# A change to a kernel

A Trainium2 kernel in raw Bass. Each change is traced through the code before it is run; then its result is given, and at the end why.

## The inputs

From the reference program:

~~~python
D_MODEL = 1024
BATCH = 1
SEQ = 256
DEPTH = 2
GRID_W = 64
CTX_LEN = 256
RMS_EPS = 1e-6
ROPE_BASE = 10000.0
FNET_GROUPS = 4
FNET_GROUP_DIM = 64
FNET_WIDTH = FNET_GROUPS * FNET_GROUP_DIM
NA_HEADS = 12
NA_HEAD_DIM = 64
NA_WIDTH = NA_HEADS * NA_HEAD_DIM
NA_KH = 8
NA_KW = 16
NA_KEYW = 2 * NA_KW
NA_NCB = GRID_W // NA_KW
AB_IN = FNET_WIDTH + 3 * NA_WIDTH
AB_OUT = FNET_WIDTH + NA_WIDTH
RET_HEADS = 4
RET_DK = D_MODEL // RET_HEADS
RET_DV = 2 * RET_DK
RET_QK = RET_HEADS * RET_DK
RET_V = RET_HEADS * RET_DV
RET_IN = 2 * RET_QK + 2 * RET_V
RET_CHUNK = 128
N_EXPERTS = 16
N_GROUPS = 4
EXPERTS_PER_GROUP = N_EXPERTS // N_GROUPS
TOP_K = 2
D_EXPERT = D_MODEL // 2
DEPTH_2 = 1
EPS = 1e-6
ATTN_GROUPS = ((128, 1), (512, 4), (2048, 16))
N_GROUPS_2 = 3
HEADS_PER_GROUP = 8
HEAD_DIM = 64
ATTN_WIDTH = HEADS_PER_GROUP * HEAD_DIM
N_ATTN_HEADS = N_GROUPS_2 * HEADS_PER_GROUP
ATTN_QKV_COLS = N_GROUPS_2 * 3 * ATTN_WIDTH
NUM_BUCKETS = 32
REL_MAX_DISTANCE = 1024
def setup_inputs(seed=0):
    out = dict(first_inputs(seed))
    for name, value in second_inputs(seed + 1).items():
        if name != "x":
            out[name + "_2"] = value
    return out
def setup_inputs(seed=0):
    import zlib
    import numpy as np
    out = dict(_drawn_inputs(seed))
    spreads = {}
    factors = {'na_rpb': 8.0,
     'norm_w_2': 3.946,
     'q_norm_w_2': 8.0,
     'k_norm_w_2': 8.0,
     'rel_bias_2': 3.478,
     'lb_fwd_2': 3.077,
     'lb_bwd_2': 3.207,
     'hg_norm_w_2': 8.0}
    for name, (base, spread) in spreads.items():
        noise = np.random.default_rng([zlib.crc32(name.encode()), seed]).standard_normal(out[name].shape)
        drawn = base * np.exp(spread * noise) if base else spread * noise
        out[name] = jnp.asarray(drawn.astype(out[name].dtype))
    for name, factor in factors.items():
        out[name] = (out[name] * factor).astype(out[name].dtype)
    return out
~~~

## The kernel

This version passes the check below. Parts that the changes do not touch are left out, as marked.

~~~python
from contextlib import ExitStack
import numpy as np
import concourse.bass as bass
from concourse import mybir
F32 = mybir.dt.float32
BF16 = mybir.dt.bfloat16
F32R = mybir.dt.float32r
I32 = mybir.dt.int32
U32 = mybir.dt.uint32
ALU = mybir.AluOpType
ACT = mybir.ActivationFunctionType
AX = mybir.AxisListType
P = 128
D = 1024
KT = D // P
# ... lines 16 to 30 left out
EXPERTS = 16
# ... lines 32 to 64 left out
    at, out = 0, {}
# ... lines 66 to 69 left out
CST, CST_N = columns(("ident", P), ("ones", P), ("ones64", P), ("flip", P), ("flip64", P), ("tri", P), ("iota", P), ("tie", 16), ("tok", 8), ("row1", 16), ("fold", 16))
# ... lines 71 to 83 left out
def constants():
    f = np.float32
    i128 = np.arange(P)
    cst = np.zeros((P, CST_N), f)
# ... lines 88 to 95 left out
    cst[:, CST["tok"]] = np.stack([np.tile(i128[:, None], (1, 4)), np.tile(np.arange(4)[None], (P, 1))], -1).reshape(P, 8)
# ... lines 97 to 132 left out
    for g, (window, dil) in enumerate(GROUPS):
# ... lines 134 to 138 left out
    return dict(cst=cst, ca=ca, cb=cb, cc=cc, sel=sel.reshape(EXPERTS, EXPERTS * P))
def build(nc, w_all, h0, smalls, rpb, cst_d, ca_d, cb_d, cc_d, sel_d, toep_d, xtok_d, y_d, out_d):
    ctx = ExitStack()
    with ctx:
        def sb(name, cols):
            return ctx.enter_context(nc.sbuf_tensor(name, [P, cols], F32))
        def sem(name):
            return ctx.enter_context(nc.semaphore(name))
        ps = ctx.enter_context(nc.psum_tensor("ps", [P, 8, 512], F32))
        with nc.sbuf_tensor("ring", [P, SLOTS * BLK], F32) as ring:
            pass
        ring_r = ctx.enter_context(nc.sbuf_tensor("ring_r", [P, SLOTS * BLK], F32R))
        with nc.sbuf_tensor("hT", [P, KT * T], F32) as hT_:
# ... lines 152 to 154 left out
        with nc.sbuf_tensor("XT", [P, KT * T], F32) as XT_:
            pass
        XT = XT_[:, :].rearrange("p (k t) -> p k t", k=KT)
        XT_lo = ctx.enter_context(nc.sbuf_tensor("XT_lo", [P, KT * T], F32R))[:, :].rearrange("p (k t) -> p k t", k=KT)
        cst = sb("cst", CST_N)
# ... lines 160 to 169 left out
        with nc.sbuf_tensor("arena", [P, 30400], F32) as arena:
            pass
        with nc.sbuf_tensor("arena_r", [P, 30400], F32R) as arena_r:
            pass
        with nc.sbuf_tensor("below_lo", [P, 6144], F32), nc.sbuf_tensor("last_lo", [P, 4096], F32R) as last_lo:
            pass
        with nc.sbuf_tensor("reto_xs", [P, 4096], F32R) as reto_xs, nc.sbuf_tensor("below_g", [P, 10240], F32), \
                nc.sbuf_tensor("reto_los", [P, 4096], F32R) as reto_los:
# ... lines 178 to 184 left out
        def area(at, cols):
            assert at + cols <= 30400
            return arena[:, at:at + cols]
# ... lines 188 to 190 left out
        ident = cst[:, CST["ident"]]
        ones = cst[:, CST["ones"]]
        ones64 = cst[:, CST["ones64"]]
        flip, flip64 = cst[:, CST["flip"]], cst[:, CST["flip64"]]
# ... lines 195 to 217 left out
        gated = area(13312, 1024).rearrange("p (b t) -> p b t", b=2)
        hid = area(16384, 2048).rearrange("p (m t) -> p m t", m=4)
        sel = area(18432, 2048).rearrange("p (e m) -> p e m", e=EXPERTS)
# ... lines 221 to 226 stand in the diff
        ey = area(12288, 2048).rearrange("p (b c) -> p b c", b=2)
        ehT_hi, ehT_lo = (area_r(at, 512).rearrange("p (k s) -> p k s", k=4) for at in (0, 512))
        cg = area(0, 8192).rearrange("p (w t c) -> p w t c", w=2, t=4)
# ... lines 230 to 276 left out
        probs2 = [[area(at, 768) for at in pair] for pair in ((26112, 29184), (27648, 28416), (12288, 13056))]
# ... lines 278 to 283 left out
        tok_row = ctx.enter_context(nc.sbuf_tensor("tok_row", [P, 8], I32))
# ... lines 285 to 308 left out
        xt_mm, xt_ev, x_st, sel_rdy, pos_mm, full_rdy, slots_rdy, ix_mm, ix_rdy = map(sem, (
            "xt_mm", "xt_ev", "x_st", "sel_rdy", "pos_mm", "full_rdy", "slots_rdy", "ix_mm", "ix_rdy"))
        f_x, f_xa, f_xd, f_u1, f_u3, f_s, f_h, f_ht, f_he, f_d, f_ya, f_hh, f_cmb, f_cT = map(sem, (
            "f_x", "f_xa", "f_xd", "f_u1", "f_u3", "f_s", "f_h", "f_ht", "f_he", "f_d", "f_ya", "f_hh", "f_cmb", "f_cT"))
        f_c = sem("f_c")
        hi_rdy, lo_rdy, split_used, mr_mm, mr_ev, mt_mm, mt_ev = map(sem, (
            "hi_rdy", "lo_rdy", "split_used", "mr_mm", "mr_ev", "mt_mm", "mt_ev"))
        xg_ld, y_st = ([[sem(f"{n}{i}{j}") for j in range(2)] for i in range(2)] for n in ("xg_ld", "y_st"))
        c_ld = [sem(f"c_ld{i}") for i in range(3)]
# ... lines 318 to 336 left out
        NORM_COLS = [(0, T), (0, T), (0, T), (SEQ, T), (SEQ, T)]
        ROUTER_K = [(0, 2, 4, 6, 1, 3, 5, 7), range(KT)]
        def squares_of(i):
            if i == 1:
# ... lines 341 to 348 stand in the diff
        def na_q(seg, q):
            return slice(seg * SEQ + q * P, seg * SEQ + (q + 1) * P)
        def half(h):
            return slice(HD * (h % 2), HD * (h % 2) + HD)
# ... lines 353 to 474 left out
        def split_signal(n, q):
            return (lo_rdy if q < 3 else w_free[n % SLOTS]), 1
        block = ctx.enter_context(nc.Block())
        @block.sync
        def _(sp):
# ... lines 480 to 482 left out
            sp.dma_start(cst[:, :], cst_d).then_inc(ld_cst, 16)
            for j in range(SLOTS):
                sp.dma_start(slot(j), w_all[j]).then_inc(w_full[j], 16)
            holds = {B_MOE0 + 1: (x_st, 64), B_ADA3 + 2: (y_st[0][1], 128), B_RET: (f_cmb, 3), B_IB + 1: (y_st[1][1], 128), B_Z1: (f_cmb, 6)}
# ... lines 487 to 504 left out
        @block.gpsimd
        def _(pool):
            def gather(layer):
# ... lines 508 to 514 stand in the diff
                        pool.wait_ge(f_x, EXPERTS * layer + e - 1)
                    pool.indirect_dma_start(xg[:, e % 2], None, xtok_d, bass.IndirectOffsetOnAxis(
                        ap=slot_tok[:, e:e + 1].bitcast(U32), axis=0)).then_inc(xg_ld[layer][e % 2], 16)
                for j in range(2):
                    pool.wait_ge(y_st[layer][j], 128)
                for t, (landed, _) in enumerate(tile_ld(layer)):
                    for w in range(2):
                        pool.indirect_dma_start(cg[:, w, t], None, y_d, bass.IndirectOffsetOnAxis(
                            ap=tok_row[:, 4 * w + t:4 * w + t + 1].bitcast(U32), axis=0)).then_inc(landed, 16)
# ... lines 524 to 538 left out
            for i, (hp, q) in enumerate(AT_PAIRS):
# ... lines 540 to 546 left out
        def _(pe):
            def arrive(n):
                pe.wait_ge(w_full[n % SLOTS], 16 * (n // SLOTS + 1))
            def chain(out, pairs):
                for i, (a, b) in enumerate(pairs):
                    last = nc.tensor.matmul(out, a, b, start=(i == 0), stop=(i == len(pairs) - 1))
                return last
# ... lines 554 to 556 left out
            def warm(bank, n):
                some = cst[:, 0:256].bitcast(BF16)
                for _ in range(n):
                    nc.tensor.matmul(ps[:, bank, :], some[:, 0:P], some, start=True, stop=True)
# ... lines 561 to 571 left out
            def mod_cols_of(a, bank, after=1):
# ... lines 573 to 576 left out
                for c in range(4):
                    last = nc.tensor.matmul(ps[:, bank, at + 2 * c:at + 2 * c + 2], rows_of(a)[:, c // 2, c % 2 * P:(c % 2 + 1) * P],
                                            cst[:, CST["fold"]][:, 0:2], start=True, stop=True)
# ... lines 580 to 582 left out
            def three_terms(out, a_hi, a_lo, b_hi, b_lo, first, final):
                for i, (a, b) in enumerate(((a_hi, b_hi), (a_lo, b_hi), (a_hi, b_lo))):
                    last = nc.tensor.matmul(out, a, b, start=(first and i == 0), stop=(final and i == 2))
                return last
            def norm_sum(i, k, first=0, weight=ones, bank=7):
                a, b = NORM_COLS[i]
                pe.wait_ge(nm_sq, KT * i + k + 1)
                last = nc.tensor.matmul(ps[:, bank, 0:b - a], weight, squares_of(i)[:, k], start=(k == first), stop=(k == KT - 1))
                if k == KT - 1:
                    last.then_inc(nm_ms, 1)
            def norm_after(layer, k):
                if layer == 0:
                    norm_sum(2, k)
                else:
                    norm_sum(4, k, weight=sum_w[:, k:k + 1].broadcast_to([P, P]))
# ... lines 598 to 612 left out
            def router(layer):
# ... lines 614 to 617 left out
                for i, k in enumerate(ROUTER_K[layer]):
# ... lines 619 to 632 left out
                for tt in tts:
                    last = nc.tensor.matmul(ps[:, 6, tt * 16:tt * 16 + 16], rt_cols[:, tt * P:(tt + 1) * P],
                                            cst[:, CST["fold"]], start=True, stop=True)
# ... lines 636 to 646 left out
                nt = len(tts)
                chosen = rt[:, 704:704 + 16 * nt]
                nc.tensor.matmul(ps[:, 5, 0:16 * nt], cst[:, CST["tri"]], chosen, start=True, stop=False, skip_group_check=True)
                for j in range(1, nt):
                    nc.tensor.matmul(ps[:, 5, 16 * j:16 * nt], ones, chosen[:, 0:16 * (nt - j)], start=False, stop=(j == nt - 1),
                                     skip_group_check=True)
                chain(ps[:, 5, 64:80], [(ones, chosen[:, 16 * j:16 * j + 16]) for j in tts]).then_inc(pos_mm, 1)
# ... lines 654 to 673 left out
            def routed(layer):
                for s_, n in ((up1, 64), (up3, 64), (hid_rdy, 2), (dn_free, 2), (dn_mm, 128), (gT_mm, 1), (gb_mm, 16)):
                    pe.sem_inc(s_, n)
# ... lines 677 to 688 stand in the diff
                        pe.wait_ge(lo_rdy, e * 9 + (9 * c + 3 * n + q + 1))
                    else:
                        pe.wait_ge(w_free[(base + n) % SLOTS], e + ((base + n) // SLOTS + 1))
                def quarter(e, j, n, q, to, ks, cols, first, final, done=None):
                    quarter_wait(e, n, q)
                    for i, k in enumerate(ks):
                        for m, (x, w) in enumerate(((x_hi, w_hi), (x_lo, w_hi), (x_hi, w_lo))):
# ... lines 696 to 706 stand in the diff
                    last.then_inc(f_x, 1)
                def turn_hidden(j, c2):
                    for k in (2 * c2, 2 * c2 + 1):
                        last = nc.tensor.transpose(ps[:, 4, k * P:(k + 1) * P], eh[:, j, k * P:(k + 1) * P], ident)
                    last.then_inc(f_ht, 1)
                def turn(e, j, first, last_e, half_e):
                    some = not (first and j == 0)
                    pe.wait_ge(f_xa, e + (c + 1))
                    pe.wait_ge(f_xd, e + (c + 1))
# ... lines 716 to 721 left out
                    for q in range(4):
# ... lines 723 to 725 left out
                        if q == 2:
                            pe.wait_ge(f_h, e * 2 + (2 * c + 1))
                            if some:
# ... lines 729 to 735 stand in the diff
                    if some:
                        pe.wait_ge(f_ya, e + c)
                    for k in range(4):
# ... lines 739 to 744 left out
                                               k == 0, k == 3)
                            if k == 3:
                                last.then_inc(f_d, 1)
# ... lines 748 to 755 stand in the diff
                with pe.Fori(1, EXPERTS // 2 - 1) as i:
                    for j in range(2):
                        turn(i * 2 + j, j, False, False, i)
# ... lines 759 to 763 left out
                else:
                    pe.wait_ge(f_ya, 2 * EXPERTS)
                    warm(3, 40)
                for m in range(KT):
                    if m >= 2:
                        pe.wait_ge(f_cT, (KT - 1) * layer + m - 1)
                    for t in range(nt):
# ... lines 771 to 780 left out
                else:
                    warm(3, 16)
            def dense(layer):
                for s_, n in ((f_x, 16), (f_u1, 16), (f_u3, 32), (f_ht, 32), (f_d, 32), (ix_mm, 2), (f_c, 8),
# ... lines 785 to 795 left out
            def experts(layer):
# ... lines 797 to 809 left out
                with pe.Fori(0, EXPERTS) as e:
                    for m in range(4):
                        pe.wait_ge(hid_rdy, e * 4 + (u0 + m + 1))
                        for j, wj, done in ((0, w1, up1), (1, w3, up3)):
                            if m == 0:
                                arrive_e(e, base + j)
                            chain(ps[:, 2 * (m % 2) + j, 0:n],
# ... lines 817 to 821 left out
                    for m in range(8):
                        pe.wait_ge(dn_free, e * 8 + (d0 + m + 1))
                        chain(ps[:, 4 + m % 2, 0:n],
# ... lines 825 to 835 left out
            warm(3, 6)
# ... lines 837 to 854 left out
            for b in range(1, 5):
# ... lines 856 to 863 left out
                if b >= 3:
                    each, first = (4, 14) if b == 3 else (2, 16)
# ... lines 866 to 1000 left out
            for h in range(RET_H):
# ... lines 1002 to 1014 left out
                chain(ps[:, 4, 0:SEQ], [(ones, sqR[:, m]) for m in range(4)]).then_inc(rn_mm, 1)
# ... lines 1016 to 1076 left out
            def gla_scores(h):
                if h >= 2:
                    pe.wait_ge(pt_rdy, h - 1)
                A, B = h % 2, 2 + h % 2
                def part(c, n, at, width, keys, queries, bank=A):
# ... lines 1082 to 1095 left out
                for j in range(2):
                    for d in range(2):
                        pair = slice(64 * j, 64 * j + 64)
# ... lines 1099 to 1251 left out
        def _(act):
# ... lines 1253 to 1274 left out
            def norm_hi(i, k, seg, n, to, both=False):
                act.wait_ge(mod_ready, i + 2)
                act.wait_ge(nm_tmp, NORM_AT[i] + n + 1)
                part = XT[:, k, seg * SEQ:(seg + 1) * SEQ]
                for dst in (to[:, k], part)[:2 if both else 1]:
                    last = nc.scalar.activation(dst, part, ACT.Identity, scale=gains[:, i, k, seg:seg + 1],
                                                bias=modc[:, i // 2, 24 * (i % 2) + k, seg:seg + 1])
                last.then_inc(nm_x, 1)
            def norm_out(i):
                a, b = NORM_COLS[i]
                act.wait_ge(mod_ready, i + 2)
                for n, k in enumerate(ROUTER_K[i // 2]):
                    act.wait_ge(nm_tmp, NORM_AT[i] + n + 1)
                    for seg in range(1) if i == 1 and k % 2 else range(a // SEQ, 2):
                        part = XT[:, k, seg * SEQ:(seg + 1) * SEQ]
                        last = nc.scalar.activation(part, part, ACT.Identity, scale=gains[:, i, k, seg:seg + 1],
                                                    bias=modc[:, i // 2, 24 * (i % 2) + k, seg:seg + 1])
                    last.then_inc(nm_x, 1)
            def router(layer):
                nt = 4 if layer == 0 else 2
                table(ACT.Sigmoid)
                act.wait_ge(rt_mm, 2 * layer + 1)
                nc.scalar.activation(rt_cols[:, 0:nt * P], ps[:, 0, 0:nt * P], ACT.Copy).then_inc(rt_sig, 1)
                for tt in range(nt):
                    act.wait_ge(xt_mm, 4 * layer + tt + 1)
                    nc.scalar.activation(xtok[:, tt], ps[:, 1 + 2 * (tt % 2):3 + 2 * (tt % 2), :].rearrange("p b c -> p (b c)"),
                                         ACT.Copy).then_inc(xt_ev, 1)
                    if tt == 0:
                        act.wait_ge(rt_mm, 2 * layer + 2)
                        nc.scalar.activation(rt[:, 64:64 + 16 * nt], ps[:, 6, 0:16 * nt], ACT.Sigmoid).then_inc(rt_sig, 1)
                    act.wait_ge(xt_ev, 4 * layer + tt + 1)
                    act.dma_start(xtok_d[tt * P:(tt + 1) * P], xtok[:, tt]).then_inc(x_st, 16)
# ... lines 1307 to 1315 left out
            def routed(layer):
# ... lines 1317 to 1320 left out
                def copy_rows(e, j):
                    act.wait_ge(f_x, e + (c + 1))
                    nc.scalar.activation(x_hi[:, j], ps[:, 0:2, :].rearrange("p b (k s) -> p (b k) s", k=4), ACT.Copy).then_inc(f_xa, 1)
                def split(e, n, qs):
                    b = base + n
                    for q in qs:
                        if q == 0:
                            act.wait_ge(w_full[b % SLOTS], e * 16 + 16 * (b // SLOTS + 1))
                        if (n, q) == (1, 3):
                            act.wait_ge(f_u1, e + (c + 1))
                        elif n == 2 and q % 2:
                            act.wait_ge(f_u3, e * 2 + (2 * c + 1 + q // 2))
                        elif q < 3:
                            act.wait_ge(split_used, e * 8 + (8 * c + (1, 4, 7)[n] + (q // 2 if n == 2 else q)))
                        elif layer or not isinstance(e, int) or e:
                            act.wait_ge(f_d, e * 2 + 2 * c)
                        nc.scalar.activation(w_hi[:, q], slot(b, "p (q c) -> p q c", q=4)[:, q], ACT.Copy).then_inc(hi_rdy, 1)
# ... lines 1338 to 1340 left out
                                         ps[:, 4, c2 * 256:c2 * 256 + 256].rearrange("p (k s) -> p k s", k=2),
                                         ACT.Copy).then_inc(f_hh, 1)
                def turn(e, j, first, last_e, half_e):
                    split(e, 1, range(4))
                    act.wait_ge(f_u1, e + (c + 1))
                    nc.scalar.activation(es[:, j], ps[:, 2, :], ACT.Silu).then_inc(f_s, 1)
                    split(e, 2, (0, 1, 2))
                    hidden_hi(e, 0)
                    split(e, 2, (3,))
                    hidden_hi(e, 1)
                    if not last_e:
                        copy_rows(e + 1, 1 - j)
                        split(e + 1, 0, range(4))
                    act.wait_ge(f_d, e * 2 + (2 * c + 2))
                    if not first:
                        act.wait_ge(y_st[layer][j], half_e * 16)
# ... lines 1357 to 1359 left out
                split(0, 0, range(4))
# ... lines 1361 to 1378 left out
            def dense(layer):
                for s_, n in ((f_xa, 16), (f_s, 16), (f_ya, 16), (f_hh, 32), (hi_rdy, 192), (y_st[layer][1], 128)):
                    act.sem_inc(s_, n)
                nt = 4 if layer == 0 else 2
                act.wait_ge(gT_mm, layer + 1)
                nc.scalar.activation(gateT[0:EXPERTS, 0:nt * P], ps[0:EXPERTS, 1, 0:nt * P], ACT.Copy).then_inc(gT_ev, 1)
                for e in range(EXPERTS):
                    act.wait_ge(gb_mm, EXPERTS * layer + e + 1)
                    nc.scalar.activation(Gt[:, e, 0:nt * P], ps[:, 2 + e % 4, 0:nt * P], ACT.Copy).then_inc(gb_ev, 1)
# ... lines 1388 to 1730 left out
        def _(dve):
            steps = [0]
            def link(ins):
                steps[0] += 1
                ins.then_inc(dve_step, 1)
                dve.wait_ge(dve_step, steps[0])
            def mods_out(a, bank, at=0):
                dve.wait_ge(mt_mm, 12 if a == 10 else a + 1)
                layer, m = a // 12, 4 * (MOD_ORDER[a] if a < 4 else a % 12)
                nc.vector.tensor_tensor(modc[:, layer, m:m + 4], ps[:, bank, at:at + 8].rearrange("p (m s) -> p m s", s=2),
                                        sm[:, SM["ada_b"]][:, 48 * layer + m:48 * layer + m + 4].unsqueeze(2).broadcast_to([P, 4, 2]),
                                        ALU.add).then_inc(mt_ev, 1)
                if a in (1, 3):
                    dve.wait_ge(mt_ev, a + 1)
                    half_k = slice(m - 8, m - 4)
                    nc.vector.scalar_tensor_tensor(
                        gains[:, 0, half_k], modc[:, 0, m:m + 4], 1.0,
                        sm[:, SM["norm_g"]][:, half_k].unsqueeze(2).broadcast_to([P, 4, 2]), ALU.add, ALU.mult
                    ).then_inc(mod_ready, 1)
                elif a % 6 == 3:
                    dve.wait_ge(mt_ev, a + 1)
                    n = a // 6
                    nc.vector.scalar_tensor_tensor(
                        gains[:, n], modc[:, layer, m - 4:m + 4], 1.0,
                        sm[:, SM["norm_g"]][:, KT * n:KT * (n + 1)].unsqueeze(2).broadcast_to([P, KT, 2]), ALU.add, ALU.mult
                    ).then_inc(mod_ready, 1)
            def norm(i):
# ... lines 1758 to 1765 left out
                for n, k in enumerate(ROUTER_K[i // 2] if i else range(KT)):
# ... lines 1767 to 1776 left out
            def z_split(*ps_):
                for p in ps_:
                    dve.wait_ge(dw_hi, DW_Z + p + 1)
                    nc.vector.tensor_tensor(z_part(p, ring_r), z_part(p, ring), as_f32(z_hi(p)), ALU.subtract).then_inc(dw_lo, 1)
# ... lines 1781 to 1793 left out
            def rank(src, out, q):
                bj = src.unsqueeze(2).broadcast_to([P, q, 4, 4])
                bi = src.unsqueeze(3).broadcast_to([P, q, 4, 4])
                gt = rt[:, 192:192 + 16 * q].rearrange("p (q i j) -> p q i j", q=q, i=4)
                eq = rt[:, 448:448 + 16 * q].rearrange("p (q i j) -> p q i j", q=q, i=4)
                tie = cst[:, CST["tie"]].unsqueeze(1).broadcast_to([P, q, 16])
                nc.vector.tensor_tensor(gt, bj, bi, ALU.is_gt)
                link(nc.vector.tensor_tensor(eq, bj, bi, ALU.is_equal))
# ... lines 1802 to 1804 left out
                link(nc.vector.tensor_reduce(out, eq, AX.X, ALU.add))
            def router(layer):
                nt = 4 if layer == 0 else 2
                q = 4 * nt
                scores = rt[:, 64:64 + 16 * nt]
                biased = rt[:, 128:128 + 16 * nt]
                rk = rt[:, 704:704 + 4 * q]
                gs, grk, den = rt[:, 768:768 + q], rt[:, 800:800 + q], rt[:, 832:832 + nt]
                val = rt[:, 896:896 + 4 * q]
                v3 = lambda x: x.rearrange("p (q j) -> p q j", j=4)
                dve.wait_ge(rt_sig, 2 * layer + 2)
                link(nc.vector.tensor_tensor(biased.rearrange("p (t e) -> p t e", t=nt), scores.rearrange("p (t e) -> p t e", t=nt),
                                             sm[:, SM["router_b"]].unsqueeze(1).broadcast_to([P, nt, 16]), ALU.add))
                rank(v3(biased), v3(rk), q)
                link(nc.vector.tensor_scalar(rk, rk, 1.5, None, ALU.is_lt))
                link(nc.vector.tensor_tensor(val, rk, biased, ALU.mult))
                link(nc.vector.tensor_reduce(gs, v3(val), AX.X, ALU.add))
                rank(v3(gs), v3(grk), nt)
                link(nc.vector.tensor_scalar(grk, grk, 0.5, None, ALU.is_lt))
                nc.vector.tensor_tensor(v3(rk), v3(rk), grk.unsqueeze(2).broadcast_to([P, q, 4]), ALU.mult).then_inc(sel_rdy, 1)
                dve.wait_ge(sel_rdy, layer + 1)
                link(nc.vector.tensor_tensor(val, rk, scores, ALU.mult))
                link(nc.vector.tensor_reduce(den, val.rearrange("p (t e) -> p t e", t=nt), AX.X, ALU.add))
                link(nc.vector.reciprocal(den, den))
                nc.vector.tensor_tensor(rt[:, 0:16 * nt].rearrange("p (t e) -> p t e", t=nt), val.rearrange("p (t e) -> p t e", t=nt),
                                        den.unsqueeze(2).broadcast_to([P, nt, 16]), ALU.mult).then_inc(gate_ready, 1)
                dve.wait_ge(pos_mm, layer + 1)
                link(nc.vector.tensor_reduce(rt2[:, 448:449], ps[:, 5, 64:80], AX.X, ALU.max))
# ... lines 1833 to 1836 left out
            def routed(layer):
# ... lines 1838 to 1840 left out
                nt = 4 if layer == 0 else 2
                c = EXPERTS * layer
                te = lambda x: x.rearrange("p (t e) -> p t e", t=nt)
                n16 = 16 * nt
                chosen, gates = rt[:, 704:704 + n16], rt[:, 0:n16]
                at, val, top = rt2[:, 0:n16], rt2[:, 64:64 + n16], rt2[:, 128:128 + n16]
                tmp, tmp2 = rt2[:, 192:192 + n16], rt2[:, 256:256 + n16]
                rmax, rsum, gmax, gmin = (rt2[:, 320 + 8 * j:320 + 8 * j + nt] for j in range(4))
                link(nc.vector.scalar_tensor_tensor(at, ps[:, 5, 0:n16], 1.0, chosen, ALU.add, ALU.mult))
                link(nc.vector.tensor_scalar(at, at, -1.0, None, ALU.add))
                def hot(t, a, b):
                    shape = [P, b - a, P]
                    return nc.vector.tensor_tensor(slots[:, t, a:b], cst[:, CST["iota"]].unsqueeze(1).broadcast_to(shape),
                                                   at[:, 16 * t + a:16 * t + b].unsqueeze(2).broadcast_to(shape), ALU.is_equal)
# ... lines 1855 to 1884 stand in the diff
                    dve.wait_ge(f_xa, e + (c + 1))
                    nc.vector.tensor_tensor(x_lo[:, j], ps[:, 0:2, :].rearrange("p b (k s) -> p (b k) s", k=4),
                                            as_f32(x_hi[:, j]), ALU.subtract).then_inc(f_xd, 1)
                def split(e, n, qs):
                    for q in qs:
                        dve.wait_ge(hi_rdy, e * 12 + (q0 + 4 * n + q + 1))
                        nc.vector.tensor_tensor(w_lo[:, q], slot(base + n, "p (q c) -> p q c", q=4)[:, q], as_f32(w_hi[:, q]),
                                                ALU.subtract).then_inc(*split_signal(base + n, q))
# ... lines 1893 to 1897 left out
                    nc.vector.tensor_tensor(eh[:, j, cols], es[:, j, cols], ps[:, (1, 3)[c2], 0:256], ALU.mult).then_inc(f_h, 1)
                def hidden_lo(e, c2):
                    dve.wait_ge(f_hh, e * 2 + (2 * c + 1 + c2))
                    nc.vector.tensor_tensor(ehT_lo[:, 2 * c2:2 * c2 + 2],
# ... lines 1902 to 1919 stand in the diff
                with dve.Fori(1, EXPERTS // 2 - 1) as i:
                    for j in range(2):
                        turn(i * 2 + j, j, False, False, i)
# ... lines 1923 to 1928 left out
                for t, (landed, before) in enumerate(tile_ld(layer)):
                    dve.wait_ge(landed, before + 32)
                    link(nc.vector.tensor_scalar(cg[:, 0, t], cg[:, 0, t], gmax[:, t:t + 1], None, ALU.mult))
                    nc.vector.scalar_tensor_tensor(cg[:, 0, t], cg[:, 1, t], gmin[:, t:t + 1], cg[:, 0, t], ALU.mult,
                                                   ALU.add).then_inc(f_cmb, 1)
                t0 = 0 if layer == 0 else SEQ
                for m in range(KT):
                    dve.wait_ge(f_c, KT * layer + m + 1)
                    for seg in range(t0 // SEQ, 2):
                        part = hT[:, m, seg * SEQ:(seg + 1) * SEQ]
                        last = nc.vector.scalar_tensor_tensor(part, ps[:, m % 2, seg * SEQ - t0:(seg + 1) * SEQ - t0],
                                                              modc[:, layer, 40 + m, seg:seg + 1], part, ALU.mult, ALU.add)
                    last.then_inc(f_cT if m < KT - 1 else res_done, 1)
                if layer == 0:
                    late_mods()
# ... lines 1944 to 1950 stand in the diff
                    mods_out(12, 7, 64)
                experts(layer)
                if layer == 0:
# ... lines 1954 to 1958 left out
            def experts(layer):
# ... lines 1960 to 1962 left out
                dve.wait_ge(x_st, 64 if layer == 0 else 96)
# ... lines 1964 to 1980 left out
                for m in range(KT):
                    for seg in range(t0 // SEQ, 2):
                        part = hT[:, m, seg * SEQ:(seg + 1) * SEQ]
                        last = nc.vector.scalar_tensor_tensor(part, acc[:, m, seg * SEQ - t0:(seg + 1) * SEQ - t0],
                                                              modc[:, layer, 40 + m, seg:seg + 1], part, ALU.mult, ALU.add)
# ... lines 1986 to 1999 left out
            nc.vector.tensor_copy(tok_bf[:, :], cst[:, CST["tok"]])
# ... lines 2001 to 2011 left out
            def mix_early(j):
                p, k = mix_half(j)
                dve.wait_ge(dw_hi, j + 1)
                nc.vector.tensor_tensor(mix_lo(p)[:, k], mix_part(p, ring)[:, k], as_f32(mix_hi(p)[:, k]),
                                        ALU.subtract).then_inc(dw_lo, 1)
            def mix_split(p):
                dve.wait_ge(dw_hi, DW_MIX + p + 1)
                nc.vector.tensor_tensor(mix_lo(p), mix_part(p, ring), as_f32(mix_hi(p)), ALU.subtract).then_inc(dw_lo, 1)
            for k in range(KT):
# ... lines 2021 to 2029 left out
                for seg in range(2):
                    part = XT[:, k, seg * SEQ:(seg + 1) * SEQ]
                    last = nc.vector.tensor_scalar(part, part, gains[:, 0, k, seg:seg + 1], modc[:, 0, k, seg:seg + 1],
# ... lines 2033 to 2036 left out
                nc.vector.tensor_tensor(XT_lo[:, k], XT[:, k], as_f32(mix_x[:, k]), ALU.subtract).then_inc(nm_lo, 1)
# ... lines 2038 to 2048 left out
            for q in range(2):
                b = bias_na[:, q].rearrange("p h (r c) -> p (h r) c", c=GRID_W)
                shape = [P, NA_H * ROWS, GRID_W]
                link(nc.vector.tensor_tensor(b, b, ca[:, CA["keep"]].unsqueeze(1).broadcast_to(shape), ALU.mult))
                bias_rdy = nc.vector.tensor_tensor(b, b, ca[:, CA["shut"]].unsqueeze(1).broadcast_to(shape), ALU.add)
# ... lines 2054 to 2058 left out
            def mixo_split(p):
                n = B_MIXO + p // 4
                dve.wait_ge(dw_hi, DW_MO + p + 1)
                nc.vector.tensor_tensor(part_of(n, p % 4, False, ring_r), part_of(n, p % 4, False, ring), as_f32(mo_w[p % 5]),
                                        ALU.subtract).then_inc(dw_lo, 1)
            def mixo_x(k):
                dve.wait_ge(xo_hi, k + 1)
                nc.vector.tensor_tensor(XT_lo[:, k], XT[:, k], as_f32(mo_x[:, k]), ALU.subtract).then_inc(nm_lo, 1)
# ... lines 2067 to 2091 left out
            for m in range(8):
# ... lines 2093 to 2096 left out
                for seg in range(2):
                    part = hT[:, m, seg * SEQ:(seg + 1) * SEQ]
# ... lines 2099 to 2104 left out
            def norm_lo(i, k, seg, n, hi, scaled=False):
                dve.wait_ge(nm_x, NORM_AT[i] + n + 1)
                part = XT[:, k, seg * SEQ:(seg + 1) * SEQ]
# ... lines 2108 to 2110 left out
                nc.vector.tensor_tensor(XT_lo[:, k, seg * SEQ:(seg + 1) * SEQ], part, as_f32(hi[:, k]), ALU.subtract).then_inc(nm_lo, 1)
            def ret_split(p):
                n = B_RET + p // 4
                dve.wait_ge(dw_hi, DW_RET + p + 1)
                nc.vector.tensor_tensor(part_of(n, p % 4, p // 4 in RET_V, ring_r), part_of(n, p % 4, p // 4 in RET_V, ring),
                                        as_f32(ret_hi(p)), ALU.subtract).then_inc(dw_lo, 1)
# ... lines 2117 to 2180 left out
            def reto_split(p):
                dve.wait_ge(dw_hi, DW_RETO + p + 1)
                nc.vector.tensor_tensor(reto_part(p, ring_r), reto_part(p, ring), as_f32(reto_hi(p)), ALU.subtract).then_inc(dw_lo, 1)
            def reto_rows(h):
                dve.wait_ge(xo_hi, KT + h + 1)
                nc.vector.tensor_tensor(reto_lo[:, 4 * h:4 * h + 4], gR[:, 4 * h:4 * h + 4], as_f32(reto_x[:, 4 * h:4 * h + 4]),
                                        ALU.subtract).then_inc(nm_lo, 1)
# ... lines 2188 to 2226 left out
            for k in range(KT + 1):
# ... lines 2228 to 2230 left out
                if k:
                    dve.wait_ge(nm_x, NORM_AT[4] + k)
                    nc.vector.tensor_tensor(XT_lo[:, k - 1, LAT], XT[:, k - 1, LAT], as_f32(z_x[:, k - 1]),
                                            ALU.subtract).then_inc(nm_lo, 1)
# ... lines 2235 to 2301 left out
            nc.vector.tensor_tensor(v16(32), a[:, 1], v16(0), ALU.subtract).then_inc(lb_s, 1)
# ... lines 2303 to 2357 left out
            for p in range(61, 89):
                z_split(p)
                if 69 < p < 86 and p % 2 == 0:
                    k = (p - 70) // 2
                    dve.wait_ge(xo_hi, KT + RET_H + k + 1)
                    nc.vector.tensor_tensor(g_lo[:, k], g_b[:, k], as_f32(g_hi[:, k]), ALU.subtract).then_inc(nm_lo, 1)
# ... lines 2364 to 2372 left out
            def last_split(p):
                dve.wait_ge(dw_hi, DW_LAST + p + 1)
                nc.vector.tensor_tensor(last_part(p, ring_r), last_part(p, ring), as_f32(last_hi(p)), ALU.subtract).then_inc(dw_lo, 1)
            def attended_lo(hp):
                dve.wait_ge(xo_hi, 2 * KT + RET_H + hp + 1)
                nc.vector.tensor_tensor(at_lo[:, hp], z2[:, hp], as_f32(at_hi[:, hp]), ALU.subtract).then_inc(nm_lo, 1)
# ... lines 2379 to 2381 left out
            for i in range(len(AT_PAIRS) + 3):
# ... lines 2383 to 2400 left out
                if i >= 3:
# ... lines 2402 to 2404 left out
                    part = z2[:, hp, q * P:(q + 1) * P]
                    nc.vector.tensor_tensor(part, part, ps[:, 7, 0:P], ALU.mult).then_inc(sx_ev, 1)
# ... lines 2407 to 2421 left out
            def summed_lo(m):
                dve.wait_ge(xo_hi, 2 * KT + RET_H + 4 + m + 1)
                nc.vector.tensor_tensor(zg_lo[:, m], zgA[:, m], as_f32(zg_hi[:, m]), ALU.subtract).then_inc(nm_lo, 1)
# ... lines 2425 to 2499 left out
~~~

## The check

Each version is built for the chip and then run in the instruction-level simulator with its race detector on. The run must end, and the outputs must be finite and agree with the reference within bounds. A version can fail by a data race, a semaphore race, a deadlock, NaN or inf, wrong values, a read of memory that it has not written, or a refusal by the build. The simulator fills memory that was never written with NaN and refuses most reads of bytes that still belong to an earlier tile. The race detector takes semaphore waits and drains, with what follows from them, as order. Queue order serves between TensorE's matmuls and transposes, except in the row-tile case below; on another engine it does not order a compute instruction's write after an earlier compute instruction's read, whatever the distance. It also counts as data races, when nothing orders them, two engines on one PSUM bank and 32-partition quadrant, reads included; two matmuls from different row tiles of one tiling mode into one bank and quadrant; and two Pool instructions in which different Q7 cores both read or both write the same 16 partitions, the cores being counted from each operand's start partition. A wait on an engine's compute instruction covers its earlier compute instructions. Most reads of SBUF or PSUM bytes last written under another tensor's name are refused, padding included.

## Change 1, to the kernel above

~~~diff
--- before.py
+++ after.py
@@ -221,6 +221,7 @@
         gateT = area(20480, 512)
         xtok = area(0, 4096).rearrange("p (t c) -> p t c", t=4)
         slots = area(4096, 4096).bitcast(BF16).rearrange("p (t e s) -> p t e s", t=4, e=EXPERTS)
+        first_slots = area(8192, 512).rearrange("p (t s) -> p t s", t=4)
         xg = area(8192, 2048).rearrange("p (b c) -> p b c", b=2)
         es = area(10240, 1024).rearrange("p (b f) -> p b f", b=2)
         eh = area(11264, 1024).rearrange("p (b f) -> p b f", b=2)
@@ -341,8 +342,8 @@
                 return area(0, 4096).rearrange("p (k t) -> p k t", k=KT)
             return XT[:, :, CTX] if i == 4 else XT[:, :, slice(*NORM_COLS[i])]
         def tile_ld(layer):
-            return ((c_ld[0], 0), (xg_ld[0][0], 128), (xg_ld[0][1], 128), (c_ld[2], 0)) if layer == 0 else \
-                ((c_ld[1], 0), (xg_ld[1][0], 128))
+            return ((c_ld[0], 0), (xg_ld[0][0], 112), (xg_ld[0][1], 128), (c_ld[2], 0)) if layer == 0 else \
+                ((c_ld[1], 0), (xg_ld[1][0], 112))
         NA_PAIRS = [(seg, hp, q) for seg in (1, 0) for hp in range(NA_H // 2) for q in range(2)]
         AT_PAIRS = [(hp, q) for hp in range(AT_H // 2) for q in range(2)]
         AT0 = len(NA_PAIRS)
@@ -508,7 +509,7 @@
                 nt = 4 if layer == 0 else 2
                 pool.wait_ge(ix_rdy, 2 * layer + 1)
                 pool.wait_ge(x_st, 64 if layer == 0 else 96)
-                for e in range(EXPERTS):
+                for e in range(1, EXPERTS):
                     if e == 2:
                         pool.wait_ge(ix_rdy, 2 * layer + 2)
                     if e >= 2:
@@ -677,12 +678,20 @@
                 nt = 4 if layer == 0 else 2
                 c = EXPERTS * layer
                 base = B_MOE0 if layer == 0 else B_MOE1
-                for part, es_ in enumerate((range(2), range(2, EXPERTS))):
-                    pe.wait_ge(slots_rdy, 2 * layer + part + 1)
+                def list_rows(part, es_):
+                    pe.wait_ge(slots_rdy, 3 * layer + part + 1)
                     for e in es_:
-                        last = chain(ps[:, 6, 2 * e:2 * e + 2],
+                        last = chain(ps[:, 7, 160 + 2 * e:162 + 2 * e],
                                      [(slots[:, t, e], tok_bf[:, 2 * t:2 * t + 2]) for t in range(nt)])
                     last.then_inc(ix_mm, 1)
+                def pick_rows():
+                    pe.wait_ge(slots_rdy, 3 * layer + 1)
+                    for k in range(KT):
+                        if k == 2:
+                            list_rows(1, range(1, 2))
+                        last = chain(ps[:, k // 4, (k % 4) * P:(k % 4 + 1) * P],
+                                     [(xtok[:, t, k * P:(k + 1) * P], first_slots[:, t]) for t in range(nt)])
+                    last.then_inc(f_x, 1)
                 q0 = 12 * c
                 def quarter_wait(e, n, q):
                     if q < 3:
@@ -696,11 +705,10 @@
                             last = nc.tensor.matmul(to, x[:, j, k], w[:, q, i * cols:(i + 1) * cols],
                                                     start=(first and i == 0 and m == 0), stop=(final and i == len(ks) - 1 and m == 2))
                     last.then_inc(split_used if done is None else done, 1)
-                def turn_rows(e, j, half_e, first):
-                    pe.wait_ge(xg_ld[layer][j], half_e * 16 + 16)
-                    if not first:
-                        pe.wait_ge(f_xa, e + c)
-                        pe.wait_ge(f_xd, e + c)
+                def turn_rows(e, j, half_e):
+                    pe.wait_ge(xg_ld[layer][j], half_e * 16 + 16 * j)
+                    pe.wait_ge(f_xa, e + c)
+                    pe.wait_ge(f_xd, e + c)
                     for k in range(KT):
                         last = nc.tensor.transpose(ps[:, k // 4, (k % 4) * P:(k % 4 + 1) * P],
                                                    xg[:, j, k * P:(k + 1) * P], ident)
@@ -729,7 +737,9 @@
                                 pe.wait_ge(f_he, e * 2 + 2 * c)
                             turn_hidden(j, 0)
                     if not last_e:
-                        turn_rows(e + 1, 1 - j, half_e + j, False)
+                        turn_rows(e + 1, 1 - j, half_e + j)
+                    if first and j == 0:
+                        list_rows(2, range(2, EXPERTS))
                     pe.wait_ge(f_h, e * 2 + (2 * c + 2))
                     pe.wait_ge(f_he, e * 2 + (2 * c + 1))
                     turn_hidden(j, 1)
@@ -748,8 +758,9 @@
                         if k < 3:
                             last.then_inc(split_used, 1)
                 pe.wait_ge(xt_ev, 4 * layer + nt)
-                warm(3, 8)
-                turn_rows(0, 0, 0, layer == 0)
+                if layer == 1:
+                    warm(3, 6)
+                pick_rows()
                 warm(3, 5)
                 for j in range(2):
                     turn(j, j, True, False, 0)
@@ -1855,30 +1866,28 @@
                 def tokens(part, a, b):
                     dve.wait_ge(ix_mm, 2 * layer + part)
                     pair = rt2[:, 384 + 2 * a:384 + 2 * b].rearrange("p (e h) -> p e h", h=2)
-                    link(nc.vector.tensor_copy(pair, ps[:, 6, 2 * a:2 * b].rearrange("p (e h) -> p e h", h=2)))
+                    link(nc.vector.tensor_copy(pair, ps[:, 7, 160 + 2 * a:160 + 2 * b].rearrange("p (e h) -> p e h", h=2)))
                     nc.vector.scalar_tensor_tensor(slot_tok[:, a:b], pair[:, :, 1], float(P), pair[:, :, 0], ALU.mult,
                                                    ALU.add).then_inc(ix_rdy, 1)
+                first_at = at.rearrange("p (t e) -> p t e", t=nt)[:, :, 0:1].broadcast_to([P, nt, P])
+                nc.vector.tensor_tensor(first_slots[:, 0:nt], cst[:, CST["iota"]].unsqueeze(1).broadcast_to([P, nt, P]), first_at,
+                                        ALU.is_equal).then_inc(slots_rdy, 1)
                 for t in range(nt):
-                    last = hot(t, 0, 2)
-                last.then_inc(slots_rdy, 1)
-                hot(0, 2, EXPERTS)
-                tokens(1, 0, 2)
-                for t in range(1, nt):
-                    last = hot(t, 2, EXPERTS)
+                    last = hot(t, 1, 2)
                 last.then_inc(slots_rdy, 1)
                 link(nc.vector.tensor_tensor(te(tmp), te(ps[:, 5, 0:n16]), cst[:, CST["row1"]].unsqueeze(1).broadcast_to([P, nt, 16]), ALU.add))
-                link(nc.vector.tensor_tensor(val, tmp, chosen, ALU.mult))
-                nc.vector.tensor_reduce(rsum, te(val), AX.X, ALU.add)
-                link(nc.vector.tensor_reduce(rmax, te(val), AX.X, ALU.max))
-                nc.vector.tensor_scalar(tok_row[:, 0:nt], rmax, -1.0, None, ALU.add)
-                link(nc.vector.tensor_tensor(te(top), te(val), rmax.unsqueeze(2).broadcast_to([P, nt, 16]), ALU.is_equal))
-                link(nc.vector.tensor_tensor(rsum, rsum, rmax, ALU.subtract))
-                nc.vector.tensor_scalar(tok_row[:, 4:4 + nt], rsum, -1.0, None, ALU.add)
-                link(nc.vector.tensor_tensor(tmp, top, gates, ALU.mult))
-                link(nc.vector.tensor_tensor(tmp2, gates, tmp, ALU.subtract))
-                nc.vector.tensor_reduce(gmax, te(tmp), AX.X, ALU.add)
-                link(nc.vector.tensor_reduce(gmin, te(tmp2), AX.X, ALU.add))
-                tokens(2, 2, EXPERTS)
+                def weights_of_rows():
+                    link(nc.vector.tensor_tensor(val, tmp, chosen, ALU.mult))
+                    nc.vector.tensor_reduce(rsum, te(val), AX.X, ALU.add)
+                    link(nc.vector.tensor_reduce(rmax, te(val), AX.X, ALU.max))
+                    nc.vector.tensor_scalar(tok_row[:, 0:nt], rmax, -1.0, None, ALU.add)
+                    link(nc.vector.tensor_tensor(te(top), te(val), rmax.unsqueeze(2).broadcast_to([P, nt, 16]), ALU.is_equal))
+                    link(nc.vector.tensor_tensor(rsum, rsum, rmax, ALU.subtract))
+                    nc.vector.tensor_scalar(tok_row[:, 4:4 + nt], rsum, -1.0, None, ALU.add)
+                    link(nc.vector.tensor_tensor(tmp, top, gates, ALU.mult))
+                    link(nc.vector.tensor_tensor(tmp2, gates, tmp, ALU.subtract))
+                    nc.vector.tensor_reduce(gmax, te(tmp), AX.X, ALU.add)
+                    link(nc.vector.tensor_reduce(gmin, te(tmp2), AX.X, ALU.add))
                 q0 = 12 * c
                 base = B_MOE0 if layer == 0 else B_MOE1
                 def copy_rows(e, j):
@@ -1902,18 +1911,32 @@
                                             ps[:, 4, c2 * 256:c2 * 256 + 256].rearrange("p (k s) -> p k s", k=2),
                                             as_f32(ehT_hi[:, 2 * c2:2 * c2 + 2]), ALU.subtract).then_inc(f_he, 1)
                 def turn(e, j, first, last_e, half_e):
-                    split(e, 1, range(4))
+                    begin = first and j == 0
+                    if begin:
+                        for t in range(1, nt):
+                            split(e, 1, range(4 * (t - 1) // (nt - 1), 4 * t // (nt - 1)))
+                            last = hot(t, 2, EXPERTS)
+                        last.then_inc(slots_rdy, 1)
+                    else:
+                        split(e, 1, range(4))
                     gate_half(e, j, 0)
                     split(e, 2, (0, 1))
                     hidden_lo(e, 0)
                     gate_half(e, j, 1)
                     split(e, 2, (2,))
+                    if begin:
+                        tokens(2, 2, EXPERTS)
                     hidden_lo(e, 1)
                     split(e, 2, (3,))
                     if not last_e:
                         copy_rows(e + 1, 1 - j)
                         split(e + 1, 0, range(4))
-                split(0, 0, range(4))
+                    if begin:
+                        weights_of_rows()
+                split(0, 0, (0,))
+                tokens(1, 1, 2)
+                split(0, 0, (1, 2, 3))
+                hot(0, 2, EXPERTS)
                 copy_rows(0, 0)
                 for j in range(2):
                     turn(j, j, True, False, 0)
@@ -1944,7 +1967,7 @@
                 steps.append(steps[0])
             def dense(layer):
                 for s_, n in ((f_xd, 16), (f_h, 32), (f_he, 32), (f_cT, KT - 1), (f_cmb, 4 if layer == 0 else 2),
-                              (ix_rdy, 2), (slots_rdy, 2), (lo_rdy, 144)):
+                              (ix_rdy, 2), (slots_rdy, 3), (lo_rdy, 144)):
                     dve.sem_inc(s_, n)
                 after, steps[0] = steps.pop(), steps.pop()
                 if layer == 0:
~~~

### Trace

1. The hunks, in order.
- `first_slots`: new fp32 view, arena columns 8192–8703, inside `xg[:, 0]` (8192–9215).
- `tile_ld`: base of `xg_ld[layer][0]` goes from 128 to 112.
- `gather`: starts at expert 1.
- PE: `list_rows` uses bank 7 at column 160. `pick_rows` builds expert 0's rows into banks 0–1 from `xtok` and `first_slots`. `turn_rows` drops its `first` argument and gets a new wait value. Listing part 2 moves into turn 0. Warm counts change.
- DVE: a `first_slots` write; `slots_rdy` now three per layer; tokens, one-hots and `weights_of_rows` move into turn 0.
- `dense`: `slots_rdy` increment becomes 3.

2. Counts of `xg_ld`. Even gathers are e = 2..14, seven of them, 112; odd are 1..15, eight, 128. The wait is `half_e * 16 + 16 * j`. For e=1 (j=1, half 0) it is 16; e=2 (j=0, half 1) 16; e=3 (j=1, half 1) 32; e=14 (half 7) 112; e=15 128. All match the gathers so far, and the bases 112 and 128 agree with `before + 32`.

3. Counts of `f_x`. `pick_rows` gives one and fifteen `turn_rows` give fifteen, 16 per layer, as `dense` adds. `slots_rdy`: first_slots, `hot(t, 1, 2)`, and the end of `begin` make three; PE waits 3l+1, 3l+2 and 3l+3. `ix_mm` stays at two. These close.

4. Does gather e=2 overwrite `first_slots` while PE reads it? It targets `xg[:, 0]` and waits `f_x >= 16 * layer + 1`, which the last pick matmul raises. Gather e=1 writes 9216–10239, disjoint. Closed. DVE writes `first_slots` under the arena name before `slots_rdy` 3l+1, on which PE waits.

5. Shapes and numbers. `first_at` is [P, nt, 1] broadcast to [P, nt, 128]; unchosen positions are -1, so their columns are zero. `xtok` as the stationary operand gives [features, slots], the layout that the transposes gave. Unused slots are now zero rows. Eight groups run one after another in disjoint columns, four to each of banks 0 and 1; clearing bits does not disturb finished data, as the Trainium skill's PSUM page states.

6. Is bank 7 a conflict? `tokens(1, 1, 2)` reads 162–163 after `ix_mm` 2l+1; the next listing waits `slots_rdy` 3l+3, later on DVE. `tokens(2, ...)` waits for `ix_mm` 2l+2. The printed users of bank 7 are otherwise norm sums and modulation columns. The down projection's banks are left out.

7. Deadlock in turn 0? With nt=4 the splits are 0, 1, then 2–3; with nt=2 all four. DVE raises `slots_rdy` 3l+3 after these, which need ACT's `hi_rdy`, whose last wait is `f_u1`, raised by PE before listing. PE then does `turn_rows(1, 1, 0)`, needing only gather 1, which needs `ix_rdy` 2l+1 from `tokens(1, 1, 2)`. `tokens(2, ...)` precedes `hidden_lo(e, 1)` on DVE, and PE lists before it needs that. Gather 2 then follows `ix_rdy` 2l+2. No cycle.

8. `weights_of_rows` now comes after the `ix_rdy` increment on which Pool waits. Is `tok_row` ordered before Pool's combine gather? Pool waits `y_st` 128 on both buffers; those stores follow down projections that need later DVE `lo_rdy` increments, after `weights_of_rows`. Closed. `at`, `chosen` and `gates` have no printed overwrite before their late use.

9. What did the removed e=0 gather wait order? Formerly Pool waited `x_st` (64, or 96 in layer 1), gathered e=0, and PE's `turn_rows(0, ...)` waited on that gather. So everything after PE's first rows followed the completed `xtok` stores. `pick_rows` waits only `xt_ev` and `slots_rdy`: the copies into `xtok`, not the DMAs out of it.

10. Who next writes `xtok`'s columns 0–4095? `ehT_hi, ehT_lo = (area_r(at, 512)... for at in (0, 512))` occupy 0–1023, exactly `xtok[:, 0]`. ACT writes `ehT_hi` in `hidden_hi(0, 0)`; DVE writes `ehT_lo` in `hidden_lo(0, 0)`. The source reader is `act.dma_start(xtok_d[...], xtok[:, tt]).then_inc(x_st, 16)`. ACT issuing the DMA does not mean that it has read its source; the Trainium skill's DMA page gives the completion semaphore as the ordering available.

11. Is there another path from `x_st` to those writes? In turn 0, `turn_hidden(j, 0)` stands at q == 2, before `turn_rows(e + 1, ...)`, the first PE wait that depends on a gather. It raises `f_ht`, and ACT goes on to `hidden_hi`. The gather e=1 wait therefore comes too late in PE order.

12. Layer 0: `holds` has `B_MOE0 + 1: (x_st, 64)`. ACT's `split(0, 1, ...)` waits `w_full` of block base+1, presumably the held block, before `hidden_hi`. DVE follows through `hi_rdy`. That closes layer 0, if the left-out loop applies the hold before issuing the block.

13. Layer 1: `holds` has no `B_MOE1` entry and none at (x_st, 96). ACT's turn 0 waits `w_full`, `f_u1`, `f_u3`, `split_used`, `f_d`; `y_st` is skipped by `first`. PE waits `f_xa`, `f_xd`, `lo_rdy`, `w_free`, `f_h`; DVE's chain waits `hi_rdy`, `f_xa`, `ix_mm`, `f_hh`. The printed `x_st` waits in routed code are Pool's, and in turn 0 Pool's result reaches PE only through `xg_ld`. So the layer-1 store of tile 0 reads 0–1023 with no printed order before ACT's write at columns 0–255 or DVE's at 512–767. Some header, router and sync lines are left out; none printed supplies the order.

14. Weighing. Counts, shapes and progress hold. The fault met first is the layer-1 overlap: a DMA read of `xtok[:, 0]` against writes of `ehT_hi` and `ehT_lo`, whose only printed order went through the gather of expert 0. In time the store probably finishes first, so values would likely be right, but a detector that goes by waits and drains, with what follows from them, should report it. The forecast is a data race, with the left-out lines as the remaining doubt.

Verdict before the run: it fails with a data race (chance of passing: 27 in 100).

### Result

The version failed with a data race.

~~~text
RaceCondition: Single-core race (core 0)
WRITE(arena_r) without proper synchronization with prior op READ(arena) that updates x_st to 80, but this WRITE only waited on x_st >= 64. The prior op is SDMA packets on HWDGE queue of Activation (qActDynamicHW) engines 0,1,2,3,4,5,6,7,8,9,10,11,12,13,14,15 (#36 on engine 0).
Prior Instruction I-11563 : ACT DMACopy wait:S[xt_ev]>=5 out=[dt.float32@xtok_d_set:[[1024, 128], [1, 1024]]] in=[dt.float32@arena_set:[[30400, 128], [1, 1024]]] queue=qActDynamicHW mode=Copy oob_is_err=True cce_op=AluOpType.bypass single_packet=False ant_dge_precooked=True  update:S[x_st]+=16
Current Instruction I-11613 : ACT Activation wait:S[f_ht]>=33 out=[dt.float32r@arena_r_set:[[30400, 128], [1, 256]]] in=[dt.float32@ps_set+2048:[[4096, 128], [1, 256]], 0, 1, 0] func=ActivationFunctionType.Copy  update:S[f_hh]++1
~~~

## Trying a fix

Step 13 found this. The prior READ, bringing `x_st` to 80, is layer 1's first `xtok` store; the current WRITE is `hidden_hi(0, 0)`, ordered only by 64. ACT must wait for 96, since stores share `x_st`; DVE's `ehT_lo` follows through `f_hh`.

~~~diff
--- before.py
+++ after.py
@@ -1357,4 +1357,6 @@
                     nc.scalar.activation(es[:, j], ps[:, 2, :], ACT.Silu).then_inc(f_s, 1)
                     split(e, 2, (0, 1, 2))
+                    if first and j == 0:
+                        act.wait_ge(x_st, 64 if layer == 0 else 96)
                     hidden_hi(e, 0)
                     split(e, 2, (3,))
~~~

The wait stands before the first write of `ehT_hi`, and `hidden_lo` waits `f_hh` raised after it, so both writes follow all the stores. ACT issued those stores earlier and they depend on nothing later, so no cycle arises and no count changes. Layer 0 and layer 1's first copies already ran without a report. The remaining risk is a later fault in layer 1 or in the values, which the stop hid. Chance of passing: 87 in 100.

The patched version passed the check.

The pass confirms that the added wait orders layer 1's `ehT_hi` and `ehT_lo` writes after the stores; the patched version was not run on a chip. The patch cures the fault. In layer 1 it gives up the chance for `hidden_hi(0, 0)`, and for ACT's `split(0, 2, (3,))` right after it, to overlap the second store, whose source lies outside the columns that `hidden_hi` writes but which shares `x_st`. The same wait before ACT's `split(0, 0, range(4))` would also serve, earlier than needed.

## Why change 1 failed

The rule is in the Trainium skill's DMA page: the completion semaphore is the available ordering. Before the change, PE's first `turn_rows` waited for expert 0's gather, which Pool issued after its own `x_st` wait, so every later PE signal followed the stores. A chip has the same unordered read and write; a late store would put hidden values into `xtok_d`. Whether timing ever allows that was not tested.

The trace in hindsight. The forecast was right. Step 13 decided it, on the path set up in steps 9 to 11.

Step 12 rested on left-out sync lines ("presumably the held block"); the absence of a report in layer 0 agrees with its stores being covered, though it does not name the path. Step 6 left the down projection's banks open and step 13 left-out header lines; the patched version's pass, with only the wait added, leaves no bank 7 fault for the checker. One sentence of step 6 is false: norm sums and modulation columns are not the only other printed users of bank 7, since the attention loop on DVE also reads `ps[:, 7, 0:P]`; the verdict does not rest on it.

To carry over. When a change removes the first consumer of a DMA's result, check what else its wait ordered: above all, later compute writes over a store's source buffer, which need the store's completion and not merely the copy that filled the source.
